# A change to a kernel

A Trainium2 kernel in Tile. Each change is traced through the code before it is run; then its result is given, and at the end why.

## The inputs

From the reference program:

~~~python
D_MODEL = 1024
BATCH = 1
SEQ = 1024
DEPTH = 1
D_MIX = D_MODEL
POOL_WIDTH = D_MIX // 4
POOL_WINDOWS = (2, 4, 8, 16)
N_POOL_GROUPS = len(POOL_WINDOWS)
POOL_GROUP_DIM = POOL_WIDTH // N_POOL_GROUPS
SSD_WIDTH = D_MIX - POOL_WIDTH
SSD_HEAD_DIM = 64
SSD_HEADS = SSD_WIDTH // SSD_HEAD_DIM
SSD_GROUPS = 4
SSD_HEADS_PER_GROUP = SSD_HEADS // SSD_GROUPS
SSD_STATE = 128
SSD_CONV = 4
SSD_CHUNK = 128
SSD_CONV_DIM = SSD_WIDTH + 2 * SSD_GROUPS * SSD_STATE
IN_PROJ_DIM = POOL_WIDTH + SSD_WIDTH + SSD_CONV_DIM + SSD_HEADS
N_EXPERT_GROUPS = 4
EXPERTS_PER_GROUP = 8
N_EXPERTS = N_EXPERT_GROUPS * EXPERTS_PER_GROUP
TOP_K = 2
EXPERT_FF = 512
MOE_BLOCK = 128
NORM_EPS = 1e-6
N_MIXERS = 4
HEAD_DIM = 64
N_Q_HEADS = D_MODEL // HEAD_DIM
N_KV_HEADS = 4
GQA_GROUP = N_Q_HEADS // N_KV_HEADS
ATTN_Q_DIM = N_Q_HEADS * HEAD_DIM
ATTN_KV_DIM = N_KV_HEADS * HEAD_DIM
ATTN_IN_DIM = ATTN_Q_DIM + 2 * ATTN_KV_DIM
SWA_WINDOW = 128
SWA_BLOCK = 128
MOBA_BLOCK = 256
def setup_inputs(seed=0):
    out = dict(first_inputs(seed))
    for name, value in second_inputs(seed + 1).items():
        if name != "x":
            out[name + "_2"] = value
    return out
def setup_inputs(seed=0):
    import zlib
    import numpy as np
    out = dict(_drawn_inputs(seed))
    spreads = {}
    factors = {'b_group': 6.06,
     'b_router': 4.984,
     'norm_mix_2': 5.799,
     'norm_ffn_2': 4.076,
     'swa_sinks_2': 31.464}
    for name, (base, spread) in spreads.items():
        noise = np.random.default_rng([zlib.crc32(name.encode()), seed]).standard_normal(out[name].shape)
        drawn = base * np.exp(spread * noise) if base else spread * noise
        out[name] = __import__('jax').numpy.asarray(drawn.astype(out[name].dtype))
    for name, factor in factors.items():
        out[name] = (out[name] * factor).astype(out[name].dtype)
    return out
~~~

## The kernel

This version passes the check below. Parts that the changes do not touch are left out, as marked.

~~~python
from collections import deque
from contextlib import ExitStack
import numpy as _np
import concourse.bacc as _bacc
import concourse.bass as bass
import concourse.tile as _tile
from concourse import mybir
from concourse.masks import make_identity
F32 = mybir.dt.float32
F32R = mybir.dt.float32r
BF16 = mybir.dt.bfloat16
I32 = mybir.dt.int32
# ... lines 13 to 20 left out
P = 128
# ... lines 22 to 26 left out
        self.k, self.slots, self.tiles = k, slots, {}
# ... lines 28 to 34 left out
class _K:
    def __init__(self, es, nc, tc, I, out, dump=None, stop=99):
        self.nc, self.tc, self.I, self.out = nc, tc, I, out
# ... lines 38 to 41 left out
        self.slab = ent(tc.tile_pool(name="slab", bufs=1))
        self.small = ent(tc.tile_pool(name="small", bufs=2))
        self.psum = ent(tc.tile_pool(name="psum", bufs=1, space=bass.MemoryType.PSUM))
        self.acc_i = 0
    def S(self, i, shape=(P, 1024), dt=F32):
        return self.slab.tile(list(shape), dt, name=f"s{i}")
    def C(self, name, shape, dt=F32):
        return self.const.tile(list(shape), dt, name=name)
    def W(self, name, shape, dt=F32, bufs=None):
        if name == "hraw":
            bufs = 3
        return self.small.tile(list(shape), dt, name=name, bufs=bufs)
    def W1(self, name, shape, dt=F32):
        return self.small.tile(list(shape), dt, name=name, bufs=1)
    def bank(self, tag, shape=(P, 512), dt=F32):
        return self.psum.tile(list(shape), dt, name=tag)
# ... lines 58 to 61 left out
    def constants(self):
        nc, I = self.nc, self.I
        cr = self.S(31, [8, P])
        nc.sync.dma_start(cr, I["c"].rearrange("a (b p) -> (a b) p", p=P))
        self.ident = self.C("ident", [P, P])
        make_identity(nc, self.ident)
        pc = self.bank("t0")
        nc.tensor.transpose(pc[:, :8], cr, self.ident[:8, :8])
# ... lines 70 to 77 left out
        self.tri = self.C("tri", [P, P])
        nc.vector.tensor_scalar(self.tri, jp, 0.0, None, op0=ALU.is_ge)
# ... lines 80 to 86 left out
        for name, n in (("b_ada", 48), ("conv_w", 56), ("conv_b", 14)):
            q.append((st[r:r + n], rows(name, n)))
# ... lines 89 to 92 left out
        for name, n in (("ssd_norm_w", 6), ("pool_scale", 2), ("final_norm_w", 8),
                        ("norm_mix_2", 8), ("norm_ffn_2", 8)):
            q.append((st2[r:r + n], rows(name, n)))
# ... lines 96 to 101 left out
        nc.vector.tensor_reduce(self.sel, self.ident.rearrange("p (g c) -> p c g", g=4)[:, 0:12], axis=AX.X, op=ALU.add)
        self.wdt = self.S(22, [P, KC, 32])
        nc.gpsimd.memset(self.wdt, 0.0)
        self.sums, self.rr = self.C("sums", [P, 8, 2]), self.C("rr", [P, 8])
# ... lines 106 to 109 left out
        q.append((self.wdt[:, :, 0:12], I["w_in"].rearrange("a (k p) n -> (a p) k n", p=P)[:, :, 2816:2828]))
        q.append((self.dtb, _view(I["dt_bias"], 0, [[0, P], [1, 12]])))
        q.append((self.alog, _view(I["a_log"], 0, [[0, P], [1, 12]])))
        for h in range(2):
            q.append((self.dsk[64 * h:64 * h + 64], _view(I["d_skip"], h, [[0, 64], [2, 6]])))
        q.append((self.br[:, 0:4], _view(I["b_group"], 0, [[0, P], [1, 4]])))
        q.append((self.br[:, 4:36], _view(I["b_router"], 0, [[0, P], [1, 32]])))
        q.append((self.sink, _view(I["swa_sinks_2"], 0, [[0, P], [1, 16]])))
        self.little = q
    def vec_cols(self):
# ... lines 120 to 122 left out
        nc.tensor.transpose(pv[:, :n1], st[:n1], self.ident[:n1, :n1])
        nc.tensor.transpose(pv[:, 128:128 + n2], st2[:n2], self.ident[:n2, :n2])
# ... lines 125 to 134 left out
        nc, I = self.nc, self.I
# ... lines 136 to 170 left out
    def ada_rest(self, part, ks):
# ... lines 172 to 174 left out
        for k in ks:
# ... lines 176 to 183 left out
            else:
                nc.scalar.activation(raw, raw, AF.Copy, scale=self.cs[:, k:k + 1])
                nc.gpsimd.tensor_add(self.ada_acc, self.ada_acc, raw)
        if ks[-1] == KC - 1:
            self.ada_due.append((self.ada_acc, part))
    def rstd(self, ss, out, n):
        self.nc.vector.tensor_scalar(out, ss, 1.0 / n, EPS, op0=ALU.mult, op1=ALU.add)
        self.nc.gpsimd.tensor_tensor(out, out, self.mhalf[:out.shape[0]].to_broadcast(list(out.shape)), op=ALU.pow)
    def h_transposed(self, xn, t0, scale, hi, lo, ks=range(KC)):
        nc = self.nc
        for k in ks:
            pt = self.acc()
            for i in range(4):
                nc.tensor.transpose(pt[:, i * P:(i + 1) * P], xn[i][:, k * P:(k + 1) * P], self.ident)
            a, b = hi(k, t0 // 4), lo(k, t0 // 4)
            nc.scalar.activation(a, pt, AF.Copy, scale=scale[:, k:k + 1])
            nc.vector.scalar_tensor_tensor(b, pt, scale[:, k:k + 1], a, op0=ALU.mult, op1=ALU.subtract)
# ... lines 201 to 218 left out
    def proj_half(self, wt, m, hi, lo, h, evac):
        nc = self.nc
        wh, wl = wt
        ps = self.acc()
        for k in range(KC):
            for n, (a, b) in enumerate(((wh, hi), (wh, lo), (wl, hi))):
                nc.tensor.matmul(ps[:m], a[:, k, :], b(k, h),
                                 start=(k == 0 and n == 0), stop=(k == KC - 1 and n == 2))
        evac(h, ps)
    def proj_T(self, wt, m, hi, lo, evac):
        nc = self.nc
        wh, wl = wt
        ps = [self.acc(), self.acc()]
        for k in range(KC):
            for n, (a, b) in enumerate(((wh, hi), (wh, lo), (wl, hi))):
# ... lines 234 to 236 left out
        for h in range(2):
            evac(h, ps[h])
    def phase1(self):
        nc, I = self.nc, self.I
# ... lines 241 to 263 left out
        def load_x(t):
            xt.append(self.S((0, 1, 2, 3, 37, 38, 39, 40)[t]))
# ... lines 266 to 269 left out
        def square(t):
            rs[t] = self.rr[:, t:t + 1]
# ... lines 272 to 274 left out
        def norm(t):
            nc.scalar.activation(xt[t], xt[t], AF.Copy, scale=rs[t])
        def turn(h, k, name):
            banks[h, k] = self.bank(name)
            for i in range(4):
                nc.tensor.transpose(banks[h, k][:, i * P:(i + 1) * P], xt[4 * h + i][:, k * P:(k + 1) * P], self.ident)
        def put(h, k):
            raw, g = xT[k][:, h * 512:h * 512 + 512], 32 * (k % 4)
            nc.scalar.activation(raw, banks[h, k], AF.Identity, scale=sc1[:, k:k + 1], bias=sh1[:, k:k + 1])
# ... lines 284 to 288 left out
        def part_of(ps, wt, k, h):
            wh, wl = wt
            for n, (a, b) in enumerate(((wh, hi), (wh, lo), (wl, hi))):
# ... lines 292 to 300 left out
        with self.tc.manual_schedule(engines={E.PE, E.DVE, E.Activation, E.Pool}):
            names = ("r0", "r1", "t2", "t1", "a0", "a1", "a2", "r0")
            for n, pm in enumerate(self.ada_first()):
# ... lines 304 to 308 left out
                if 0 < t < 5:
                    square(t - 1)
                    norm(t - 1)
                    for k in range(6):
                        if t == 1:
                            banks[0, k] = self.bank(names[k])
                        nc.tensor.transpose(banks[0, k][:, (t - 1) * P:t * P], xt[t - 1][:, k * P:(k + 1) * P], self.ident)
# ... lines 316 to 318 left out
            wr.append(load_w())
# ... lines 320 to 369 left out
        nc.vector.tensor_tensor(xv.rearrange("p (c h) -> p c h", h=12), pd[:, :96].rearrange("p (c h) -> p c h", h=12),
                                dtb[:, None, :].to_broadcast([P, 8, 12]), op=ALU.add)
# ... lines 372 to 392 left out
        nc.vector.scalar_tensor_tensor(dta, dt, -1.0, alog[:, None, :].to_broadcast([P, 8, 12]),
# ... lines 394 to 396 left out
        nc.tensor.matmul(pa[:, 0:96], self.tri, dtaf, start=True, stop=True)
# ... lines 398 to 419 left out
        def xbc(j):
# ... lines 421 to 435 left out
            def evac(h, ps):
                nc.scalar.activation(ci[:, 4 + h * 512:4 + (h + 1) * 512], ps, AF.Copy)
            if j > 1:
                self.proj_T(wt, P, hi, lo, evac)
# ... lines 440 to 453 left out
        def ssd(p, c):
            cs = slice(c * P, (c + 1) * P)
            hs = slice(6 * p, 6 * p + 6)
            pt = self.bank("t0")
            for i in range(3):
                nc.tensor.transpose(pt[:, i * P:(i + 1) * P], xsT[3 * p + i][:, cs], self.ident)
# ... lines 460 to 463 left out
            for g in range(2):
                nc.tensor.transpose(pc[:, 256 + g * P:256 + (g + 1) * P], BT[2 * p + g][:, cs], self.ident)
            pr = [self.bank("r0"), self.bank("r1")]
            for i in range(6):
                nc.tensor.transpose(pr[i // 3][:, (i % 3) * P:(i % 3 + 1) * P],
                                    acs[:, c, 6 * p + i:6 * p + i + 1].to_broadcast([P, P]), self.ident)
            xc = x4[:, 384 * (c % 2):384 * (c % 2) + 384].rearrange("p (h d) -> p h d", d=64)
            nc.vector.tensor_tensor(xc, pt[:, 0:384].rearrange("p (h d) -> p h d", d=64),
                                    dt[:, c, hs, None].to_broadcast([P, 6, 64]), op=ALU.mult)
# ... lines 473 to 475 left out
            nc.vector.tensor_tensor(cbm, pc[:, 0:256].rearrange("p (g l) -> p g l", g=2),
                                    self.tri[:, None, :].to_broadcast([P, 2, P]), op=ALU.mult)
            m = self.W("m", [P, 2, 3, P])
            mf = m.rearrange("p g r l -> p (g r) l")
            m2 = m.rearrange("p g r l -> p g (r l)")
            for g in range(2):
                nc.vector.tensor_tensor(m[:, g], pr[g][:, 0:384].rearrange("p (r l) -> p r l", r=3),
                                        acs[:, c, 6 * p + 3 * g:6 * p + 3 * g + 3, None].to_broadcast([P, 3, P]),
# ... lines 484 to 486 left out
            for g in range(2):
                nc.vector.tensor_tensor(m[:, g], m[:, g], cbm[:, g:g + 1, :].to_broadcast([P, 3, P]), op=ALU.mult)
            ps_y = self.bank("t2")
            if c > 0:
                ce = self.W1("ce", [P, 2, 3, P])
                for g in range(2):
                    nc.scalar.activation(ce[:, g].rearrange("p r l -> p (r l)"), pr[g][:, 0:384], AF.Exp)
                    nc.gpsimd.tensor_tensor(ce[:, g], ce[:, g],
                                            CT[2 * p + g][:, None, cs].to_broadcast([P, 3, P]), op=ALU.mult)
# ... lines 496 to 500 left out
            if c < 7:
                xcd = self.W1("xcd", [P, 6, 64])
                nc.gpsimd.tensor_tensor(xcd, xc, dte[:, c, hs, None].to_broadcast([P, 6, 64]), op=ALU.mult)
# ... lines 504 to 510 left out
                else:
                    nc.vector.tensor_tensor(state[p], state[p], cdec[:, c, hs, None].to_broadcast([P, 6, 64]),
# ... lines 513 to 531 left out
        def pool_windows(j):
# ... lines 533 to 543 left out
            for h in range(2):
                pr = slice(64 * h, 64 * h + 64)
                s_ = bufs[(last - 1 + h) % 2][pr]
                t16 = self.W1("t16", [P, 16])[pr]
                nc.vector.tensor_mul(t16, s_[:, :16], inv16[pr, j, :])
                nc.vector.tensor_sub(t16, t16, uT[j][pr, :16])
                nc.vector.scalar_tensor_tensor(uT[j][pr], s_, wcol[pr, j:j + 1], uT[j][pr],
                                               op0=ALU.mult, op1=ALU.subtract)
                nc.vector.tensor_copy(uT[j][pr, :16], t16)
        def pool_map(j, h):
# ... lines 554 to 557 left out
            nc.scalar.activation(hi(j, h), ps, AF.Copy, scale=sc)
# ... lines 559 to 565 left out
        def group_norm(p, h):
# ... lines 567 to 573 left out
            r2 = self.W("r2", [P, 4, 2])
            self.rstd(pss[:, :8], r2.rearrange("p i g -> p (i g)"), 192)
            rb = self.W("hraw", [P, 4, P])
            nc.gpsimd.tensor_copy(rb.rearrange("p i (g c) -> p i g c", g=2),
                                  r2[:, :, :, None].to_broadcast([P, 4, 2, 64]))
            for jj in (0, 2, 1):
                j = 3 * p + jj
                ps = self.acc()
                for i in range(4):
                    src = rb[:, i, :] if jj == 1 else r2[:, i, jj // 2:jj // 2 + 1].to_broadcast([P, P])
                    nc.tensor.transpose(ps[:, i * P:(i + 1) * P], src, self.ident)
# ... lines 585 to 605 left out
        for c, j in enumerate((3, 4, 5, 8, 9, 12, 13)):
# ... lines 607 to 664 left out
    def bcast_into(self, dst, cols):
        nc = self.nc
        for h in range(2):
            ps = self.acc()
            for j in range(4):
                nc.tensor.transpose(ps[:, j * P:(j + 1) * P],
                                    cols[:, 4 * h + j:4 * h + j + 1].to_broadcast([P, P]), self.ident)
# ... lines 672 to 681 left out
    def out_weights(self, half, slots, raws):
        nc = self.nc
        w_out = self.I["w_out"].rearrange("a (k p) n -> (a p) k n", p=P)
        W = []
        for k in range(8):
# ... lines 687 to 691 left out
            W.append(w)
        return W
    def phase2_weights(self):
        nc = self.nc
        def g1row(half):
            dst = self.W("m", [P, 512])
            ps = self.acc()
            for j in range(4):
                nc.tensor.transpose(ps[:, j * P:(j + 1) * P],
                                    self.modc[:, 16 + 4 * half + j:17 + 4 * half + j].to_broadcast([P, P]), self.ident)
# ... lines 702 to 705 left out
    def phase2(self):
        nc, I = self.nc, self.I
        V = nc.vector
        def tile_half(t, half, W, g):
            sl = slice(half * 512, half * 512 + 512)
            ps = self.acc()
            for k in range(8):
                for n, (a, b) in enumerate(((self.ychi, 0), (self.ychi, 1), (self.yclo, 0))):
                    nc.tensor.matmul(ps, a.of(k, t), W[k][:, b], start=(k == 0 and n == 0), stop=(k == 7 and n == 2))
            tmp = self.W("hraw", [P, 512])
# ... lines 716 to 718 left out
        def load_x(t):
            xt = self.S((18, 19, 20, 21, 43, 44, 17, 22)[t])
            nc.sync.dma_start(xt, I["x"][0, t * P:(t + 1) * P, :])
            self.x1.append(xt)
# ... lines 723 to 773 left out
    def router_start(self):
        nc, I, tc = self.nc, self.I, self.tc
        V = nc.vector
# ... lines 777 to 798 left out
        V.tensor_sub(strict, self.tri, self.ident)
# ... lines 800 to 817 left out
        G = nc.gpsimd
        G.tensor_scalar(capt, i32, -3.0, 112.0, op0=ALU.mult, op1=ALU.add)
        G.tensor_scalar(capt, capt, 32.0, None, op0=ALU.max)
# ... lines 821 to 826 left out
        G.tensor_scalar(t_, baset, float(self.N3), None, op0=ALU.min)
        G.tensor_scalar(baset, baset, float(self.N2), None, op0=ALU.min)
        G.tensor_add(baset, baset, t_)
        G.tensor_add(baset, baset, i32)
        G.tensor_scalar(baset, baset, 128.0, None, op0=ALU.mult)
# ... lines 832 to 840 left out
        V.tensor_tensor(self.wr, wr, self.modc[:, 32:40, None].to_broadcast([P, KC, 36]), op=ALU.mult)
        pl = self.bank("t0")
        for k in range(KC):
            nc.tensor.matmul(pl[:, 0:36], self.modc[:, 24 + k:25 + k].to_broadcast([P, P]), wr[:, k, :],
# ... lines 845 to 851 left out
    def logit_parts(self):
        nc = self.nc
        V = nc.vector
        hT, pl = {}, {}
        def sq(t, h):
            nc.scalar.activation(self.W("hraw", [P, 512]), self.x1[t][:, h * 512:(h + 1) * 512], AF.Square,
                                 accum_out=self.sums[:, t, h:h + 1])
        def stat(t):
            r = self.rr[:, t:t + 1]
            V.tensor_add(r, self.sums[:, t, 0:1], self.sums[:, t, 1:2])
            self.rstd(r, r, D)
        def tr(t, h):
# ... lines 864 to 866 left out
            for k in range(4):
                nc.tensor.transpose(pr[:, k * P:(k + 1) * P], self.x1[t][:, (4 * h + k) * P:(4 * h + k + 1) * P],
                                    self.ident)
# ... lines 870 to 875 left out
        def lg(t):
            V.scalar_tensor_tensor(self.lg[:, t, :], pl[t][:, 0:36], self.rr[:, t:t + 1], self.br,
# ... lines 878 to 888 left out
    def h2_rows(self, t, e):
        nc = self.nc
        r = self.rr[:, t:t + 1]
# ... lines 892 to 894 left out
        else:
            nc.scalar.activation(h2, self.x1[t], AF.Copy, scale=r)
# ... lines 897 to 902 left out
    def route(self, t0, t1):
        nc = self.nc
        V = nc.vector
# ... lines 906 to 912 left out
        bc = lambda ap, m: ap[:, :, None].to_broadcast([P, n, m])
        row = lambda ap, m: ap[:, None, 0:m].to_broadcast([P, n, m])
# ... lines 915 to 930 left out
        V.tensor_tensor(em.rearrange("p t (g e) -> p t g e", g=4), el.rearrange("p t (g e) -> p t g e", g=4),
                        goh[:, :, :, None].to_broadcast([P, n, 4, 8]), op=ALU.add)
# ... lines 933 to 941 left out
        for t in range(t0, t1):
            nc.tensor.matmul(self.pk[:, 32 * t:32 * t + 32], strict, sb[:, t], start=False, stop=(t == 7))
            if t < 7:
                nc.tensor.matmul(self.pk[:, 32 * t + 32:256], onesb,
                                 sb[:, t, None].to_broadcast([P, 7 - t, 32]), start=False, stop=False)
    def dispatch(self):
        nc = self.nc
        V = nc.vector
# ... lines 950 to 956 left out
        id32 = self.ident[0:E_, 0:E_]
        col1 = lambda name: A(name, [E_, 1])
        junk = A("junk", [E_, 32])
        def rsum(out, a, b, op=ALU.mult):
            if op == ALU.mult:
                V.tensor_tensor_reduce(out=junk, in0=a, in1=b, scale=1.0, scalar=0.0, op0=op, op1=ALU.add, accum_out=out)
# ... lines 963 to 969 left out
        V.scalar_tensor_tensor(key, cnt, 32.0, rio, op0=ALU.mult, op1=ALU.add)
        rsum(keyc, key, id32)
        rsum(pos, key, keyc.to_broadcast([E_, 32]), ALU.is_gt)
# ... lines 973 to 980 left out
        rsum(nov, over.to_broadcast([E_, 8]), io128b[0:E_, 0:8], ALU.is_gt)
        rows = self.bank("t0")
        def row_of(c, i):
            nc.tensor.transpose(rows[:, 32 * i:32 * i + 32], c.to_broadcast([E_, P]), id32)
            return rows[:, None, 32 * i:32 * i + 32].to_broadcast([P, 8, 32])
        pi = self.bank("a1")
        nc.tensor.matmul(pi[0:E_, 0:1], self.tri[0:E_, 0:E_], nov, start=True, stop=True)
        caprow, baserow = row_of(cap, 0), row_of(base, 1)
        V.scalar_tensor_tensor(shift, nov, 128.0, cap, op0=ALU.mult, op1=ALU.add)
# ... lines 990 to 995 left out
        at, ov = A("at", [P, 8, 32]), A("ov", [P, 8, 32])
        V.tensor_tensor(ov, rk, caprow, op=ALU.is_ge)
        V.tensor_tensor(at, rk, baserow, op=ALU.add)
# ... lines 999 to 1006 left out
        V.tensor_tensor(ov, ov, shiftrow, op=ALU.mult)
        V.tensor_tensor(at, at, ov, op=ALU.add)
        tmp = A("tmp", [P, 2, 8, 32])
        V.tensor_tensor(tmp, oh, at[:, None].to_broadcast([P, 2, 8, 32]), op=ALU.mult)
# ... lines 1011 to 1015 left out
        V.tensor_scalar(ri, ri, 127, None, op0=ALU.bitwise_and)
# ... lines 1017 to 1021 left out
        one = lambda e, q0, q1: e.tensor_tensor(
            soh[q0 // 8][:, q0 % 8:q0 % 8 + q1 - q0], io128[:, None, :].to_broadcast([P, q1 - q0, P]),
            plc[:, q0:q1, None].to_broadcast([P, q1 - q0, P]), op=ALU.is_equal)
        for q in range(6):
            nc.gpsimd.tensor_scalar(soh[0][:, q], io128, plc[:, q:q + 1], None, op0=ALU.is_equal)
        V.tensor_tensor(boh, io128b[:, None, 0:NCOL].to_broadcast([P, 16, NCOL]),
                        colr[:, :, None].to_broadcast([P, 16, NCOL]), op=ALU.is_equal)
        V.tensor_tensor(bv, boh, val[:, :, None].to_broadcast([P, 16, NCOL]), op=ALU.mult)
# ... lines 1030 to 1032 left out
        pt = self.bank("a0")
        qs = [0, 1, 2, 3, 4, 5, 8, 9, 10, 11, 12, 13, 14, 15, 6, 7]
        for i, q in enumerate(qs):
            nc.tensor.matmul(pt[:, 0:NCOL], soh[q // 8][:, q % 8], bv[:, q, :], start=(i == 0), stop=(i == 15))
        tf = A("tf", [P, NCOL])
        V.tensor_scalar(tf, pt[:, 0:NCOL], 2048.0, None, op0=ALU.add)
# ... lines 1039 to 1044 left out
        V.tensor_scalar(tp, tf, float(T), ioc, op0=ALU.is_ge, op1=ALU.mult)
# ... lines 1046 to 1055 left out
        for i, (G, n) in enumerate(((2, self.N64), (4, self.N32))):
# ... lines 1057 to 1061 left out
        def parts_of(src, bank):
            for G, n in ((2, self.N64), (4, self.N32)):
                c, M = self.cut[G], P // G
                o = c - (NB - 16)
                for g in range(G):
                    nc.tensor.matmul(bank[M * g:M * g + M, o:o + n], self.ident[0:M, 0:M], src[0:M, c:c + n],
# ... lines 1068 to 1070 left out
        for i, (G, n) in enumerate(((2, self.N64), (4, self.N32))):
# ... lines 1072 to 1075 left out
    def gates(self):
        nc = self.nc
        V = nc.vector
# ... lines 1079 to 1083 left out
        bc = lambda ap, n: ap[:, :, None].to_broadcast([P, 8, n])
        f = lambda a: a.rearrange("p k t -> p (k t)")
        gs = A("gs", [P, 8, 4])
        V.tensor_tensor(gs, gl, bc(gmx, 4), op=ALU.subtract)
        nc.scalar.activation(gs, gs, AF.Exp)
        pg = A("pg", [P, 8])
        V.tensor_reduce(pg, gs, axis=AX.X, op=ALU.add)
# ... lines 1091 to 1105 left out
        for i, part in enumerate((gb, gl_)):
            V.tensor_tensor(gv[i], boh, part[:, :, None].to_broadcast([P, 16, NCOL]), op=ALU.mult)
# ... lines 1108 to 1129 left out
    def phase4(self):
        nc, I = self.nc, self.I
        V = nc.vector
# ... lines 1133 to 1178 left out
        def scatter(out, idx, y, n):
            nc.gpsimd.indirect_dma_start(out=out, out_offset=bass.IndirectOffsetOnAxis(ap=idx, axis=0), in_=y,
# ... lines 1181 to 1189 left out
        def rows(b, n):
# ... lines 1191 to 1195 left out
            for h in range(2):
                pr = rbank()
                for k in range(4):
                    nc.tensor.transpose(pr[:, k * P:(k + 1) * P], x[:, (4 * h + k) * P:(4 * h + k + 1) * P], self.ident)
# ... lines 1200 to 1202 left out
        def up(bs, wsrc, n=None):
            xs = [rows(b, min(P, n - P * i) if n else P) for i, b in enumerate(bs)]
            ps = [pair() for b in bs]
            for k in range(KC):
                wh, wl = weights(wsrc(k))
                s = slice((k % 4) * P, (k % 4 + 1) * P)
                for (xh, xl), pp in zip(xs, ps):
                    for n, (a, w) in enumerate(((xh, wh), (xh, wl), (xl, wh))):
# ... lines 1211 to 1214 left out
            for pp in ps:
                act = self.W("hraw", [P, 512])
                nc.scalar.activation(act, pp[0], AF.Silu)
                V.tensor_mul(act, act, pp[1])
                out.append(act)
            return out
        def down(bs, acts, wsrc, cap=None, last=False):
            at = []
            for act in acts:
                pt = rbank()
                for k in range(4):
                    nc.tensor.transpose(pt[:, k * P:(k + 1) * P], act[:, k * P:(k + 1) * P], self.ident)
                aT = self.S(self.aring[self.ai % len(self.aring)], [P, 2, 512], F32R)
                self.ai += 1
                nc.scalar.activation(aT[:, 0], pt, AF.Copy)
                V.tensor_sub(aT[:, 1], pt, aT[:, 0])
                at.append(aT)
            ps = [pair() for b in bs]
            for k in range(4):
                wh, wl = weights(wsrc(k))
                s = slice(k * P, (k + 1) * P)
                for aT, pp in zip(at, ps):
                    for n, (a, w) in enumerate(((0, wh), (0, wl), (1, wh))):
# ... lines 1238 to 1240 left out
            for i, (b, pp) in enumerate(zip(bs, ps)):
# ... lines 1242 to 1244 left out
                for h in range(2):
# ... lines 1246 to 1249 left out
                    else:
                        nc.scalar.activation(y[:, sl], pp[h], AF.Copy, scale=self.gt[:, b:b + 1])
# ... lines 1252 to 1254 left out
        def up_small(b, n, G, wsrc):
# ... lines 1256 to 1260 left out
            for k in range(8):
                nc.tensor.transpose(pr[:, k * M:(k + 1) * M], x[0:M, k * P:(k + 1) * P], self.ident[0:M, 0:M])
# ... lines 1263 to 1269 left out
            act = self.W("hraw", [P, 512])[:, 0:N // 2]
# ... lines 1271 to 1273 left out
        def down_small(b, act, G, wsrc):
            M, N = P // G, D // G
            nch = N // 256
            pt = rbank()
            for c in range(nch):
                nc.tensor.transpose(pt[:, c * P:(c + 1) * P], act[:, c * P:(c + 1) * P], self.ident)
            aT = self.S(self.aring[self.ai % len(self.aring)], [P, nch, P])
            self.ai += 1
            nc.scalar.activation(aT, pt[:, 0:nch * P].rearrange("p (c n) -> p c n", n=P), AF.Copy)
# ... lines 1283 to 1303 left out
        for pi, p in enumerate(order):
# ... lines 1305 to 1346 left out
    def norm_rows(self, x, dst, w=None):
        nc = self.nc
        ss = self.W("ss", [P, 2])
        junk = self.W("hraw", [P, 512])
        for h in range(2):
            nc.scalar.activation(junk, x[:, h * 512:(h + 1) * 512], AF.Square, accum_out=ss[:, h:h + 1])
        r = self.W("rs", [P, 1])
# ... lines 1354 to 1363 left out
    def phase5(self):
        nc, I = self.nc, self.I
        V, G = nc.vector, nc.gpsimd
# ... lines 1367 to 1372 left out
        for t in range(8):
            x.append(self.S((18, 19, 20, 21, 43, 44, 17, 22)[t]))
# ... lines 1375 to 1381 left out
        sums, rr = self.sums, self.rr
# ... lines 1383 to 1385 left out
        def turn(t, ks, banks):
            for k in ks:
                nc.tensor.transpose(banks[k][:, (t % 4) * P:(t % 4 + 1) * P], x[t][:, k * P:(k + 1) * P], self.ident)
        def split(h, k, banks):
            a, b = hi(k, h), lo(k, h)
            nc.scalar.activation(a, banks[k], AF.Copy, scale=fm[:, k:k + 1])
            V.scalar_tensor_tensor(b, banks[k], fm[:, k:k + 1], a, op0=ALU.mult, op1=ALU.subtract)
        def square(t, src, i):
            junk = self.W("hraw", [P, 1024], BF16)
# ... lines 1395 to 1397 left out
        def root(h):
            ts_ = slice(4 * h, 4 * h + 4)
            r = rr[:, ts_]
            V.scalar_tensor_tensor(r, sums[:, ts_, 0], EPS, sums[:, ts_, 1], op0=ALU.mult, op1=ALU.add)
            V.tensor_scalar(r, r, 1.0 / D, EPS * EPS, op0=ALU.mult, op1=ALU.add)
            G.tensor_tensor(r, r, self.mhalf.to_broadcast([P, 4]), op=ALU.pow)
        def root_row(h):
            pt = self.bank("t0")
            for i in range(4):
                nc.tensor.transpose(pt[:, i * P:(i + 1) * P], rr[:, 4 * h + i:4 * h + i + 1].to_broadcast([P, P]),
                                    self.ident)
            nc.scalar.activation(rrow[:, h * 512:(h + 1) * 512], pt, AF.Copy, scale=0.125)
        def first_block_out(h):
            r1 = self.W("cr1", [P, 4])
# ... lines 1412 to 1418 left out
        with self.tc.manual_schedule(engines={E.DVE, E.Activation, E.Pool}):
            b0 = [self.acc() for _ in range(3)] + [self.bank(n) for n in ("t0", "t1", "t2", "r0", "r1")]
            for t in range(4):
                turn(t, range(8), b0)
                scaled(t, G if t == 1 else V)
                if t < 3:
                    square(t, x, 0)
                if t in (0, 2):
                    square(t, z, 1)
                if t == 2:
                    square(1, z, 1)
            for k in range(8):
                split(0, k, b0)
            square(3, x, 0)
            square(3, z, 1)
            root(0)
            root_row(0)
            self.proj_half(qw[0], P, hi, lo, 0, q_evac(0))
            b1 = [self.bank(n) for n in ("t1", "t2", "r0", "r1")]
            for t in range(4, 8):
                turn(t, range(4), b1)
                scaled(t, G if t in (4, 6) else V)
                square(t, x, 0)
            self.proj_half(qw[1], P, hi, lo, 0, q_evac(1))
            b1.append(self.bank("t0"))
            for t in range(4, 8):
                turn(t, [4], b1)
            for k in range(5):
                split(1, k, b1)
            self.proj_half(qw[2], P, hi, lo, 0, q_evac(2))
            b1 += [self.bank(n) for n in ("t1", "t2", "r0")]
            for t in range(4, 8):
                turn(t, range(5, 8), b1)
            for k in range(5, 8):
                split(1, k, b1)
            for t in range(4, 8):
                square(t, z, 1)
            root(1)
            root_row(1)
            for j in range(3):
                self.proj_half(qw[j], P, hi, lo, 1, q_evac(j))
            first_block_out(0)
            first_block_out(1)
        for j in range(3, 8):
            if j > 3:
                qT[j] = self.S(19 + j)
            with self.tc.issue_after(load.ins):
                wt = self.w_tile(w, j * P, P, ring)
            self.proj_T(wt, P, hi, lo, q_evac(j))
        kd = [self.S(i) for i in (27, 28, 29, 30)]
        for j in range(2):
            def evac(h, ps):
                sl = slice(h * 512, (h + 1) * 512)
                for e in range(2):
                    pr = slice(64 * e, 64 * e + 64)
                    V.scalar_tensor_tensor(kd[2 * j + e][pr, sl], ps[pr], 8.0, rrow[pr, sl], op0=ALU.mult,
                                           op1=ALU.mult)
            self.proj_T(self.w_tile(w, 1024 + j * P, P, ring), P, hi, lo, evac)
            for e in range(2):
                nc.gpsimd.dma_start(kd[2 * j + e][64 * (1 - e):64 * (1 - e) + 64, :],
                                    kd[2 * j + e][64 * e:64 * e + 64, :])
        for t in range(8):
            nc.sync.dma_start(self.h2d[t * P:(t + 1) * P, :], x[t])
        sl44 = self.W("m", [P, 3, 256])
        nd, mk, m2 = (sl44[:, i, :] for i in range(3))
        nc.gpsimd.iota(nd, pattern=[[1, 256]], base=-128, channel_multiplier=-1, allow_small_or_imprecise_dtypes=True)
        V.tensor_scalar(mk, nd, 0.5, None, op0=ALU.is_lt)
        V.tensor_scalar(m2, nd, -127.5, None, op0=ALU.is_ge)
        V.tensor_mul(mk, mk, m2)
        V.tensor_scalar(mk, mk, -1.0, 1e30, op0=ALU.add, op1=ALU.mult)
        bias = [self.S(i, [P, 4, 256]) for i in (18, 19, 20, 21)]
        for h in range(16):
            V.scalar_tensor_tensor(bias[h // 4][:, h % 4, :], nd, 2.0 ** (-(h + 1) / 2.0), mk, op0=ALU.mult, op1=ALU.add)
        sink = self.sink
        wv = []
        for k in range(2):
            raw = self.S([16, 39][k], [P, 4, 256])
            nc.sync.dma_start(raw, w[:, 4 * k:4 * k + 4, 1280:1536])
            wh = self.S([36, 17][k], [P, 4, 256], F32R)
            wl = self.S([31, 22][k], [P, 4, 256], F32R)
# ... lines 1499 to 1518 stand in the diff
            k0 = 0 if b else 128
            nk = 256 - k0
            m = self.W("am", [P, 4])
            s_ = sc[idx] = self.S((43, 42, 16, 44)[idx % 4], [P, 4, 256]) if b else first[idx // 2][:, idx % 2]
            heads = []
            ps = [self.bank(n) for n in SB[idx % 2]]
            for i in range(4):
                e, g2 = i % 2, i // 2
                h = 4 * kv + i
                pr = slice(64 * e, 64 * e + 64)
                heads.append((i, h, ps[e][:, 256 * g2:256 * g2 + nk]))
                nc.tensor.matmul(heads[i][2], qT[h // 2][pr, qs], kd[kv][pr, b * P - 128 + k0:(b + 1) * P],
                                 start=True, stop=True)
            for i, h, ps in heads:
                V.tensor_tensor_reduce(out=s_[:, i, 0:nk], in0=ps, in1=bias[kv][:, i, k0:256], scale=1.0,
                                       scalar=sink[:, h:h + 1], op0=ALU.add, op1=ALU.max, accum_out=m[:, i:i + 1])
            nm = self.W("anm", [P, 4])
            V.tensor_scalar(nm, m, -1.0, None, op0=ALU.mult)
            es = self.W("aes", [P, 4])
            V.tensor_sub(es, sink[:, 4 * kv:4 * kv + 4], m)
            ms[idx] = nm, es, nk
        def share(idx):
            nm, es, nk = ms.pop(idx)
            s_ = sc[idx]
            den = self.W("aden", [P, 4])
            for i in range(4):
                nc.scalar.activation(s_[:, i, 0:nk], s_[:, i, 0:nk], AF.Exp, bias=nm[:, i:i + 1],
                                     accum_out=den[:, i:i + 1])
# ... lines 1547 to 1579 stand in the diff
        with self.tc.manual_schedule(engines={E.PE, E.DVE, E.Activation, E.Pool}):
            low = None
            for it in range(32 + LAG):
                done = it - LAG
                if done >= 0:
                    pT = turn(done)
                if it < 32:
                    scores(it)
                if 0 < it < 33:
                    share(it - 1)
                if low:
                    low()
                    low = None
                if done >= 0:
                    b, kv = divmod(done, 4)
                    po = values(done, pT)
                    oh_, ol_ = oh[b][:, 2 * kv:2 * kv + 2, :], ol[b][:, 2 * kv:2 * kv + 2, :]
                out = [v_proj(t) for t in fill.get(it, ())]
                if done >= 0:
                    nc.scalar.activation(oh_, po, AF.Copy)
                    low = lambda po=po, oh_=oh_, ol_=ol_: V.tensor_sub(ol_, po, oh_)
                for f in out:
                    f()
            low()
        w_out = I["swa_w_out_2"].rearrange("a (k p) n -> (a p) k n", p=P)
        W = [self.w_rows(w_out[:, k, :], 0, k, 39, *((34, 38), (36, 31), (17, 22), (33, 35), (37, 40), (23, 24),
                                                     (25, 26), (27, 28))[k]) for k in range(8)]
        for t in range(8):
            x[t] = self.S((18, 19, 20, 21, 43, 44, 42, 16)[t])
            nc.sync.dma_start(x[t], self.h2d[t * P:(t + 1) * P, :])
        self.oh, self.ol, self.wo = oh, ol, W
    FF = 22
    PAIRS = {1: ("a11", "b11"), 2: ("a12", "b21"), 3: ("s4", "b22"), 4: ("a22", "t4"), 5: ("s1", "t1"),
             6: ("s2", "t2"), 7: ("s3", "t3")}
    def phase6(self):
        nc, I = self.nc, self.I
        V, G, A = nc.vector, nc.gpsimd, nc.scalar
        FF, H = self.FF, 512
        x, oh, ol, W = self.x1, self.oh, self.ol, self.wo
        E = mybir.EngineType
        w = I["ffn_w_gate_up_2"].rearrange("a (k p) n -> (a p) k n", p=P)
        wd = I["ffn_w_down_2"].rearrange("a (k p) n -> (a p) k n", p=P)
        FP = FF // 2
        fd = self.tc.dram_tile([FP * P, 7 * H], F32, name="fd")
        td = self.tc.dram_tile([FP * P, 4 * H], F32, name="td")
        nf = self.vcol("norm_ffn_2", 0, 8)
        nfn = self.C("nfn", [P, 8])
        V.tensor_scalar(nfn, nf, -1.0, None, op0=ALU.mult)
        free = deque((29, 30, 32, 41, 39))
        bfree = deque(("a0", "a1", "a2", "t0", "t1", "t2", "r0", "r1"))
        held = {}
        def get(key, shape=(P, 1024), dt=F32):
            held[key] = free.popleft()
            return self.S(held[key], shape, dt)
        def put(*keys):
            for k in keys:
                free.append(held.pop(k))
        def bank():
            tag = bfree.popleft()
            return tag, self.bank(tag)
        def half(r):
            return slice(r * H, (r + 1) * H)
        st = {j: {} for j in range(FF)}
        seq = [(0, 1), (1, 1), (0, 2), (1, 2)] + [(j, p) for j in (0, 1) for p in (5, 6, 7, 4, 3)]
        seq += [(j, p) for j in range(2, FF - 2) for p in (1, 4, 6, 7, 5, 2, 3)]
        seq += [(j, p) for p in (1, 2, 4, 6, 7, 5, 3) for j in (FF - 2, FF - 1)]
        first = {j: min(i for i, q in enumerate(seq) if q[0] == j) for j in range(FF)}
        X = {}
        LEAD = 5
        u3s = self.W1("x4", [P, 2, H])
        def load(j):
            for n, c in (("g", 0), ("u", FF)):
                st[j][n] = get((n, j), (P, KC, P))
                nc.sync.dma_start(st[j][n], w[:, :, (c + j) * P:(c + j + 1) * P])
        def sums(j):
            g, u = st[j]["g"], st[j]["u"]
            s12, s34 = get(("s12", j), (P, 2, 4, P)), get(("s34", j), (P, 2, 4, P))
            G.tensor_add(s12[:, 0], u[:, 0:4], u[:, 4:8])
            G.tensor_sub(s12[:, 1], s12[:, 0], g[:, 0:4])
            G.tensor_sub(s34[:, 0], g[:, 0:4], u[:, 0:4])
# ... lines 1660 to 1663 left out
        def prep(i):
            prepped.append(i)
# ... lines 1666 to 1678 left out
        def product(i):
# ... lines 1680 to 1683 left out
            for k in range(4):
                for n, (a, b) in enumerate(((0, 0), (0, 1), (1, 0))):
                    nc.tensor.matmul(ps, t[:, a, k], xs[k][:, b], start=(k == 0 and n == 0), stop=(k == 3 and n == 2))
            put(("w", i))
        def evac(i):
# ... lines 1689 to 1692 left out
            def ps(p, last=True):
                if last:
                    bfree.append(s["b", p][0])
                return s["b", p][1]
            def u1():
                s["u1"] = self.W("m", [P, H])
                A.activation(s["u1"], ps(1), AF.Copy)
            def u2():
                s["u2"] = self.W("hraw", [P, H])
# ... lines 1702 to 1772 left out
        def norm(t):
            nc.sync.dma_start(self.h2d[t * P:(t + 1) * P, :], x[t])
            ss = self.W("ss", [P, 2])
            for h in range(2):
                junk = self.W("hraw", [P, H])
                A.activation(junk, x[t][:, half(h)], AF.Square, accum_out=ss[:, h:h + 1])
            r = self.W("rs", [P, 1])
# ... lines 1780 to 1783 left out
        def turned(h, k):
            tag, pt = bank()
            for i in range(4):
                nc.tensor.transpose(pt[:, i * P:(i + 1) * P], xn[4 * h + i][:, k * P:(k + 1) * P], self.ident)
            return tag, pt
# ... lines 1789 to 1800 left out
        def half0(k):
            for name, c in (("b11", k), ("b21", k + 4)):
                tag, pt = turned(0, c)
                b = temp(name, k)
                A.activation(b, pt, AF.Copy, scale=nf[:, c:c + 1])
                bfree.append(tag)
                parts(name, k, b)
        def half1(k):
# ... lines 1809 to 1812 left out
            A.activation(b, pb, AF.Copy, scale=nf[:, k + 4:k + 5])
# ... lines 1814 to 1824 left out
        ends = {(i, p): n for n, (g, q, i, p) in enumerate(steps)}
        need = {}
        for n, (g, q, i, p) in enumerate(steps):
            need.setdefault((i, p), n)
        outs = {q: n for n, (g, q, i, p) in enumerate(steps)}
# ... lines 1830 to 1832 left out
        def op_load(now):
# ... lines 1834 to 1846 left out
            coming.append((now, (i, p, n), t))
# ... lines 1848 to 1876 left out
        with self.tc.manual_schedule(engines={E.PE, E.DVE, E.Activation, E.Pool}):
            for t in range(8):
                ps = [bank(), bank()]
                for k in range(8):
                    for n, (a, b) in enumerate(((oh, 0), (oh, 1), (ol, 0))):
                        for h in range(2):
                            nc.tensor.matmul(ps[h][1], a[t][:, k, :], W[k][b][:, half(h)],
# ... lines 1884 to 1897 left out
                for h in range(2):
                    V.tensor_add(x[t][:, half(h)], x[t][:, half(h)], ps[h][1])
                    bfree.append(ps[h][0])
                norm(t)
                free.append((18, 19, 20, 21, 43, 44, 42, 16)[t])
# ... lines 1903 to 1911 left out
            evac(0)
# ... lines 1913 to 1916 left out
            evac(1)
# ... lines 1918 to 1922 left out
            evac(2)
# ... lines 1924 to 1928 left out
            evac(3)
# ... lines 1930 to 1938 left out
            evac(4)
# ... lines 1940 to 1944 left out
            for i in range(6, len(seq)):
# ... lines 1946 to 1951 left out
                evac(i - 1)
# ... lines 1953 to 1965 left out
            evac(len(seq) - 1)
            due = deque()
            sums, rr = self.sums, self.rr
            def squares(q, e, h):
                t = q + 4 * e
                A.activation(self.W("hraw", [P, H]), x[t][:, half(h)], AF.Square, accum_out=sums[:, t, h:h + 1])
            def roots(q):
                v = rr[:, q:q + 5:4]
                V.tensor_add(v, sums[:, q:q + 5:4, 0], sums[:, q:q + 5:4, 1])
                V.tensor_scalar(v, v, 1.0 / D, EPS, op0=ALU.mult, op1=ALU.add)
                G.tensor_tensor(v, v, self.mhalf.to_broadcast([P, 2]), op=ALU.pow)
            def finish(q):
                for t in (q + 4, q):
                    if q == 1:
                        A.activation(x[t], x[t], AF.Copy, scale=rr[:, t:t + 1])
                        G.tensor_mul(x[t], x[t], fin)
                    for h in range(2 if q != 1 else 0):
                        V.scalar_tensor_tensor(x[t][:, half(h)], x[t][:, half(h)], rr[:, t:t + 1],
# ... lines 1984 to 1990 left out
            for now, (g, q, i, p) in enumerate(steps):
# ... lines 1992 to 2005 left out
                for n, (e, f) in enumerate(((0, 0), (0, 1), (1, 0))):
# ... lines 2007 to 2010 left out
                if i == g[-1]:
                    add = (V if now + 2 >= outs[3] else G).tensor_add
                    x11, x12, x21, x22 = (x[q + 4 * e][:, half(h)] for e in range(2) for h in range(2))
                    if p == 1:
                        u[1] = self.W("m", [P, H])
                        A.activation(u[1], ps[1], AF.Copy)
                    if p == 6:
                        u[2] = self.W("hraw", [P, H])
# ... lines 2019 to 2035 left out
                    bfree.append(tags[p])
                pump(now, 0)
                if now == outs[q]:
                    n = now + {2: 4, 0: 4, 1: 8, 3: 1}[q]
                    due.extend((n, squares, (q, 1 - m // 2, m % 2)) for m in range(4))
                    due.append((n + 2, roots, (q,)))
                    due.append((outs[1] + {2: 1, 0: 4, 1: 11, 3: 99}[q], finish, (q,)))
# ... lines 2043 to 2045 left out
def _build(nc, tc, I, out, dump=None, stop=99):
# ... lines 2047 to 2063 left out
    I = {n: nc.dram_tensor(n, a.shape, mybir.dt.from_np(a.dtype), kind="ExternalInput").ap() for n, a in arrays.items()}
# ... lines 2065 to 2075 left out
~~~

## The check

Each version is built for the chip and then run in the instruction-level simulator with its race detector on. The run must end, and the outputs must be finite and agree with the reference within bounds. A version can fail by a data race, a semaphore race, a deadlock, NaN or inf, wrong values, a read of memory that it has not written, or a refusal by the build. The simulator fills memory that was never written with NaN and refuses most reads of bytes that still belong to an earlier tile. Tile gives a tile its slot at its first write; tiles of one tag take their slots in the order in which the code first writes them, while other ready work may be reordered; a deadlock over slots is found when the kernel is built.

## Change 1, to the kernel above

~~~diff
--- before.py
+++ after.py
@@ -1499,20 +1499,27 @@
             nc.scalar.activation(wh, raw, AF.Copy)
             V.tensor_sub(wl, raw, wh)
             wv.append((wh, wl))
-        vs = {}
+        vs, vd = {}, {}
         oh, ol, sc, ms = {}, {}, {}, {}
         first = [self.S(43, [P, 2, 4, P]), self.S(44, [P, 2, 4, P])]
         SB = (("a0", "a1"), ("r0", "r1"))
         def v_proj(t):
             if t % 4 == 0:
                 vs[t // 4] = self.S((32, 41)[t // 4], [P, 4, 256])
+                vd[t // 4] = self.S((34, 38)[t // 4], [P, 4, 256])
             ps = self.bank("t1" if t in (1, 3) else "a2")
             for k in range(8):
                 wh, wl = wv[k // 4]
                 for n, (a, b) in enumerate(((hi, wh), (hi, wl), (lo, wh))):
                     nc.tensor.matmul(ps[:, 0:256], a.of(k, t), b[:, k % 4, :],
                                      start=(k == 0 and n == 0), stop=(k == 7 and n == 2))
-            return lambda: nc.scalar.activation(vs[t // 4][:, t % 4, :], ps[:, 0:256], AF.Copy, scale=rr[:, t:t + 1])
+            def evac():
+                nc.scalar.activation(vs[t // 4][:, t % 4, :], ps[:, 0:256], AF.Copy, scale=rr[:, t:t + 1])
+                if t:
+                    G.tensor_sub(vd[t // 4][:, t % 4, :], vs[t // 4][:, t % 4, :], vs[(t - 1) // 4][:, (t - 1) % 4, :])
+                else:
+                    G.tensor_copy(vd[0][:, 0, :], vs[0][:, 0, :])
+            return evac
         def scores(idx):
             b, kv = divmod(idx, 4)
             qs = slice(b * P, (b + 1) * P)
@@ -1547,33 +1554,32 @@
             nc.scalar.activation(es, es, AF.Exp)
             V.tensor_add(den, den, es)
             V.reciprocal(den, den)
-            nc.gpsimd.tensor_tensor(s_[:, :, 0:nk], s_[:, :, 0:nk],
-                                    den[:, :, None].to_broadcast([P, 4, nk]), op=ALU.mult)
+            if nk > P:
+                G.tensor_add(s_[:, :, 0:P], s_[:, :, 0:P], s_[:, :, P:nk])
+            G.tensor_tensor(s_[:, :, 0:P], s_[:, :, 0:P], den[:, :, None].to_broadcast([P, 4, P]), op=ALU.mult)
         def turn(idx):
-            out = []
             s_ = sc.pop(idx)
-            for kt in range(2 if idx >= 4 else 1):
-                pt = self.bank(f"t{kt}", [P, 4, P])
-                for i in range(4):
-                    nc.tensor.transpose(pt[:, (i % 2) * 2 + i // 2, :], s_[:, i, kt * P:(kt + 1) * P], self.ident)
-                pT = self.W(("m", "hraw")[kt], [P, 4, P])
-                if kt == 0:
-                    nc.scalar.activation(pT, pt, AF.Copy)
-                else:
-                    V.tensor_copy(pT, pt)
-                out.append(pT)
+            pt = self.bank(f"t{idx % 2 if idx >= 4 else 0}", [P, 4, P])
+            for i in range(4):
+                nc.tensor.transpose(pt[:, (i % 2) * 2 + i // 2, :], s_[:, i, 0:P], self.ident)
+            out = [self.W("m", [P, 4, P])]
+            nc.scalar.activation(out[0], pt, AF.Copy)
+            if idx >= 4:
+                out.append(self.W("hraw", [P, 4, P]))
+                V.tensor_tensor(out[1], pt, self.tri[:, None, :].to_broadcast([P, 4, P]), op=ALU.mult)
             return out
         def values(idx, pTs):
             b, kv = divmod(idx, 4)
             if kv == 0:
                 oh[b], ol[b] = self.S(b, [P, 8, P], F32R), self.S(8 + b, [P, 8, P], F32R)
             po = self.bank((("a2", "t2") if b else ("t1", "t2"))[idx % 2], [P, 2, P])
-            nkt = len(pTs)
-            for kt, pT in enumerate(pTs):
-                kb = b - (nkt - 1) + kt
+            v = [vd[b // 4][:, b % 4]]
+            if b:
+                v.insert(0, vs[(b - 1) // 4][:, (b - 1) % 4])
+            for n, (pT, v_) in enumerate(zip(pTs, v)):
                 for e in range(2):
-                    nc.tensor.matmul(po[64 * e:64 * e + 64], vs[kb // 4][:, kb % 4, kv * 64:(kv + 1) * 64],
-                                     pT[:, 2 * e:2 * e + 2, :], start=(kt == 0), stop=(kt == nkt - 1))
+                    nc.tensor.matmul(po[64 * e:64 * e + 64], v_[:, kv * 64:(kv + 1) * 64], pT[:, 2 * e:2 * e + 2, :],
+                                     start=(n == 0), stop=(n == len(v) - 1))
             return po
         LAG = 3
         fill = {0: (0,), 1: (1,), 2: (2, 3), 3: (4,), 4: (5,), 5: (6,), 6: (7,)}
~~~

### Trace

1. Hunks in the diff's order.
 - Setup: adds the dict `vd`.
 - `v_proj`: adds `vd[t // 4] = self.S((34, 38)[t // 4], [P, 4, 256])`, so slab tags s34 and s38. The returned evacuation becomes `evac`, which gains a `G.tensor_sub`, or `G.tensor_copy` at t=0.
 - `share`: folds the columns P:nk of `s_` onto 0:P on Pool, then multiplies only 0:P by 1/den.
 - `turn`: one transposed PSUM tile, tag t0 or t1 by `idx % 2` from idx 4 on, t0 before. It gives one "m" copy and, for idx >= 4, one "hraw" tile equal to `pt` times `self.tri`.
 - `values`: the weights become `vs` of block b-1 and `vd` of block b, or only `vd[0][:, 0]` at b=0.

2. Is folding the two halves right mathematically? `nd` is j - 128 - p, from `iota(nd, pattern=[[1, 256]], base=-128, channel_multiplier=-1)`. The mask keeps nd < 0.5 and nd >= -127.5. In the first half (j < 128) that keeps j >= p + 1. In the second half, with j' = j - 128, it keeps j' <= p. For each column 0..127 exactly one half is kept. At p=0 the first half keeps 1..127 and the second keeps 0; at p=127 the first keeps none and the second keeps all.
 The masked side gets -1e30 from `tensor_scalar(mk, mk, -1.0, 1e30, ...)`, and its Exp against a finite maximum is 0. The sum therefore holds exactly the kept probability. `den` comes from `accum_out` over all nk columns before the fold, so normalisation is unchanged.

3. Does `tri` have the right orientation after the transpose? `pt` is [key j, head, query q]. `nc.tensor.matmul(pa[:, 0:96], self.tri, dtaf, ...)` computes tri.T @ dta, which as a running sum over time needs tri[k, m] = 1 for k <= m. `tri` is `is_ge` of `jp` against 0, and `strict = tri - ident` fits a triangle that includes the diagonal. The definition of `jp` is left out, but its use with `cbm`, laid out [source, l], needs the same side. So tri[j, q] is 1 for j <= q, the current-block side.
 Output = sum of p·v_prev + sum of p·[j <= q]·(v_cur - v_prev). Columns with j <= q give v_cur and the others v_prev. This is the reference result with an extra fp32 rounding of order 1e-7. Closed as correct values.

4. Block 0: `k0 = 128`, nk = 128, `s_` is `first[idx // 2][:, idx % 2]`, shape [P, 4, P]. `if nk > P` skips the fold, so no slice passes the tile's end. `turn` returns one tile and `values` has one entry, `vd[0][:, 0]`, a copy of v_0. `start` and `stop` are both true at n=0. For b=1 the lists are (pT, masked pT) and (vs[0][:, 0], vd[0][:, 1]). For b=4, `vs[3 // 4][:, 3]` is vs[0] row 3 and `vd[1][:, 0]` is v_4 - v_3. For b=7, vs[1] row 2 and vd[1] row 3. The indices agree.

5. Who writes `vd` before it is read? `fill` gives t=0 at it=0, t=1 at 1, t=2 and 3 at 2, then 4..7 at it=3..6. `for f in out: f()` runs the evacuation in the same trip. `values` for block b first runs at it = 4b + 3: it=3 for b=0, 7 for b=1, 31 for b=7. Row b of `vd` is written at it <= 6 and always earlier. The subtraction at t reads vs row t-1, whose ACT write was traced earlier; at it=2 the list runs t=2 before t=3. At t=4 it reads vs[0] row 3, from it=2. No row is read unwritten. The closures use the call's own `t` and `ps`.

6. PSUM tags with one slot each: could the alternating t0/t1 meet a live tile? `v_proj` uses t1 for t=1 (it=1) and t=3 (it=2), both evacuated in the same trip. `po` for b=0 uses t1 at idx 0 and 2 (it=3 and 5) and t2 at idx 1 and 3. The `low` of idx 2 reads t1 at it=6. The first t1 in `turn` is idx 5, at it=8, after that. From idx 4 `po` uses a2 or t2, and `turn` uses t0 or t1, so they never share a tag.
 The a2 tile of `v_proj(7)` is evacuated at it=6; `po` of idx 4 takes a2 at it=7, its `low` runs at it=8, and idx 6 takes a2 at it=9. Last trip: idx 31 at it=34 uses t1, whose idx 29 tile was read at it=32. In code order each predecessor's last read is before the next first write. No slot cycle.

7. `pt` now has two readers on different engines, `nc.scalar.activation(out[0], pt, AF.Copy)` and `V.tensor_tensor(out[1], pt, self.tri...)`. The Trainium skill's PSUM page says ACT and DVE reading one bank × quadrant together collide. Both accesses name one tile, and Tile orders any same-bank pair of two engines within a tensor. The DVE instruction has one PSUM input and one SBUF input, so the limit of one PSUM tensor input holds, and with a single SBUF input the start-quadrant hang does not arise.

8. Pool operands: `vs`, `vd`, `s_` and `den` are all SBUF, which matters because Pool has no PSUM access. The fold is in place, with output equal to in0 exactly, and in1 is disjoint. The two successive Pool operations touch the same partitions per core, and Tile adds waits as needed. `G` is `nc.gpsimd` from `V, G = nc.vector, nc.gpsimd` in phase5.

9. Engine order in the manual schedule: at it=3 Pool runs share(2) and then the subtraction for t=4. That subtraction waits for the ACT evacuation, which follows the ACT copy of `po`, which waits for PE `values(0)`. PE there needs `vd[0]` row 0 from it=0 and the idx 0 transposes, whose share ran at it=1. Every arrow points back in trace order. `turn(it - 3)` precedes `scores(it)`, and slot 43 is retaken at it=4 only after turn(1) has read `first[0]`. No cycle.

10. Slots s34 and s38: is either still held by a tile needed until late? Each vd is 4 x 256 x 4 = 4096 bytes, the default slab size, so no growth. The printed users in attention are 0-15 (oh, ol), 16, 39, 36, 17, 31, 22 (wv), 18-21 (bias), 23-26 (qT 4..7), 27-30 (kd), 32, 41 (vs), 42-44 and again 16 (scores). After the loop `w_rows` takes (34, 38) for k=0, in code after the last `values`, so those first writes follow vd's release in tag order. That is only a delay.
 The slots of `ring`, `hi`, `lo`, `rrow` and qT 0..3 are in left-out lines. The ring's and `rrow`'s uses end before this loop, while `hi`, `lo` and qT last into it. The output-weight list takes 34 and 38 first, ahead of slots visibly used in the loop, which fits their being idle here, but no printed line proves it.

11. "m" and "hraw" shapes stay [P, 4, P], and for idx >= 4 one of each per `turn`, as before; rotation over 2 and 3 slots is unchanged. The matmul operands are both F32, 64 output partitions at 0 and 64, accumulating in one bank on different quadrants, so each `start` clears only its own quadrants.

12. Weighing: the algebra, orientation, order and bank rotation close. The riskiest new access is the first write of `vd` into s34 at it=0, supported by step 10 but resting on unseen allocations. The riskiest visible one, the t1 tile of idx 5, is closed by `low` at it=6. The forecast is a pass.

Verdict before the run: it passes the check (chance of passing: 87 in 100).

### Result

The version passed the check.

## Why change 1 passed

A near version deadlocked:

~~~text
DeadlockException: Deadlock detected!
Tile s18_16141 (needed by I-16142, InstDMACopy from kernel.py::1615) is waiting for a slot of tag 's18' (without tag= or offset=, a tile's tag is its name) of pool 'slab' (bufs=1); all of that tag's slots are held by s18_14500.
Tile s19_16143 (needed by I-16144, InstDMACopy from kernel.py::1615) is waiting for a slot of tag 's19' (without tag= or offset=, a tile's tag is its name) of pool 'slab' (bufs=1); all of that tag's slots are held by s19_14501.
[cut]
~~~

From that version to this one:

~~~diff
--- before.py
+++ after.py
@@ -1560,5 +1560,5 @@
         def turn(idx):
             s_ = sc.pop(idx)
-            pt = self.bank(f"t{idx % 2}", [P, 4, P])
+            pt = self.bank(f"t{idx % 2 if idx >= 4 else 0}", [P, 4, P])
             for i in range(4):
                 nc.tensor.transpose(pt[:, (i % 2) * 2 + i // 2, :], s_[:, i, 0:P], self.ident)
~~~

It could most easily have broken at the single-slot PSUM tag `t1`, which `po` uses for idx 0 and 2 and `turn` now takes alternately with `t0`. The rule, from the code and Tile's slot scheme: inside `manual_schedule` a listed engine keeps the written order, so the last reader of a tile of a single-slot tag must not sit behind work that needs the tag's next first write.

In the near version, `f"t{idx % 2}"` gives `turn(1)` the tag `t1` at it=4. `po` of idx 0 still holds it: its last reader, `V.tensor_sub(ol_, po, oh_)` in `low()`, stands after `scores(it)`. PE waits in `turn(1)` for that read. DVE must first run the `tensor_tensor_reduce` of `scores(4)`, whose matmuls stand behind `turn(1)` on PE. That closes a cycle.

`idx % 2 if idx >= 4 else 0` keeps block 0 on `t0`. `turn` first takes `t1` at idx 5, it=8, after `low` of idx 2 at it=6; from idx 4 on `po` uses a2 or t2.

The message names s18 and s19 instead, likely downstream: `bias` holds 18 and 19, the stuck `scores` still read them, and the reloads of `x[t]` wait. The t1 pair is not in the printed part, but only this line differs.

On a chip. No chip run of this version is shown, and a pass in the simulator leaves that open.

The trace in hindsight. The forecast was right. Step 6 decided it: it followed t1 through `v_proj`, `po` and `turn`, and found idx 2's `low` at it=6 before the first t1 in `turn` at it=8, with each last read before the next first write. Step 9 confirmed that the waits point back in written order. 

Step 10 rested partly on left-out allocations ("no printed line proves it"); the pass settles the open doubt about s34 and s38. Step 3 rested on the left-out definition of `jp`; the pass settles the orientation of `tri` too. The trace did not ask what dropping the `idx >= 4` guard would do, the one thing the near run adds.

To carry over. When a change moves tiles to another single-slot PSUM tag inside a manual schedule, check for each trip that the previous tile's last reader, including a deferred one such as `low`, does not stand behind work that waits for the new tile's first write or for what stands behind that write on its engine.
